# A change to a kernel

A Trainium2 kernel in Tile. Each change is traced through the code before it is run; then its result is given, and at the end why.

## The inputs

From the reference program:

~~~python
D_MODEL = 1024
BATCH = 1
SEQ = 512
DEPTH = 2
GRID_W = 64
CTX_LEN = 256
N_MOD = 9
EPS = 1e-6
D_FF = int(round(8 * D_MODEL / 3 / 256)) * 256
HEAD_DIM = 64
GROUP_WIDTH = D_MODEL // 4
MIX_WIDTH = 4 * GROUP_WIDTH
RET_HEADS = GROUP_WIDTH // HEAD_DIM
RET_QK_DIM = HEAD_DIM
RET_V_DIM = HEAD_DIM
RET_CHUNK = 128
RET_THETA = 10000.0
FNET_GROUPS = GROUP_WIDTH // HEAD_DIM
FNET_GROUP_DIM = HEAD_DIM
ATT_Q_HEADS = GROUP_WIDTH // HEAD_DIM
ATT_KV_HEADS = ATT_Q_HEADS // 2
ATT_GROUP = ATT_Q_HEADS // ATT_KV_HEADS
ATT_QBLOCK = 128
ROPE_THETA = 10000.0
GM_GROUPS = GROUP_WIDTH // HEAD_DIM
GM_GROUP_DIM = HEAD_DIM
GM_CHUNK = 128
PROJ_WIDTHS = (RET_HEADS * RET_QK_DIM, RET_HEADS * RET_QK_DIM, RET_HEADS * RET_V_DIM, RET_HEADS * RET_V_DIM,
               FNET_GROUPS * FNET_GROUP_DIM,
               ATT_Q_HEADS * HEAD_DIM, ATT_KV_HEADS * HEAD_DIM, ATT_KV_HEADS * HEAD_DIM,
               GM_GROUPS * GM_GROUP_DIM, GM_GROUPS * GM_GROUP_DIM)
~~~

The reference program's inputs, by name, type and shape:

~~~text
x: float32 [1, 512, 1024]
c: float32 [1, 1024]
ctx: float32 [1, 256, 1024]
c_ctx: float32 [1024]
ada_w: float32 [2, 1024, 9216]
ada_b: float32 [2, 9216]
norm_ffn1: float32 [2, 1024]
ffn1_w_gu: float32 [2, 1024, 5632]
ffn1_w_down: float32 [2, 2816, 1024]
norm_mix: float32 [2, 1024]
w_in: float32 [2, 1024, 2304]
ret_log_decay_fwd: float32 [2, 4]
ret_log_decay_bwd: float32 [2, 4]
ret_norm: float32 [2, 256]
att_q_norm: float32 [2, 64]
att_k_norm: float32 [2, 64]
gmlp_norm: float32 [2, 256]
gmlp_w_s: float32 [2, 4, 128, 128]
gmlp_b_s: float32 [2, 4, 128]
w_out: float32 [2, 1024, 1024]
norm_ffn2: float32 [2, 1024]
ffn2_w_gu: float32 [2, 1024, 5632]
ffn2_w_down: float32 [2, 2816, 1024]
final_norm: float32 [1024]
~~~

## The kernel

This version passes the check below. Parts that the changes do not touch are left out, as marked.

~~~python
import math
import numpy as np
import concourse.bass as bass
import concourse.tile as tile
from concourse import mybir
from concourse.masks import make_identity
F32 = mybir.dt.float32
F32R = mybir.dt.float32r
AF = mybir.ActivationFunctionType
ALU = mybir.AluOpType
AX = mybir.AxisListType
P = 128
D = 1024
KT = 8
# ... lines 15 to 17 left out
DFF = 2816
# ... lines 19 to 22 left out
SEGA, SEGB = [(2, 4), (4,), (4,), (4,), (4,)], [(2,), (4,), (4,), (4,), (4,), (4,)]
LAT = (0, 512, 0)
CTXC = (512, 256, 1)
# ... lines 26 to 44 left out
        self.tiles = {}
        self.rings = {}
        self.live = set()
        self.last = {}
# ... lines 49 to 51 left out
        self.last[ap.tensor.name] = 1e12
        self.tiles[ap.tensor.name] = [np.full(m, base), np.zeros(m, np.int8), np.full(m, base), np.zeros(m, np.int8)]
# ... lines 54 to 114 left out
class Kernel:
# ... lines 116 to 119 left out
        self.tc, self.nc, self.I, self.out = tc, tc.nc, I, out
# ... lines 121 to 125 left out
        self.A = Eng(self, tc.nc.scalar, 2, 88.0, 1.2, 93.0)
        self.G = Eng(self, tc.nc.gpsimd, 3, 100.0, 0.42, 0.0)
# ... lines 128 to 131 left out
        self.mcols = [16, 0]
        self.ulive = 0
        self.nready = {}
# ... lines 135 to 137 left out
    def spawn(self, gen, prio):
        self.tasks.append([prio, self.t, gen])
        self.tasks.sort(key=lambda x: x[0])
# ... lines 141 to 175 left out
    def at(self, *aps):
        return self.rdy(*aps) - self.SC
    def vidle(self, slack=0.0):
        return lambda: self.V.t <= self.t + slack
    def any2(self, op, out, a, b):
        n = _free(out)
        if any(x.tensor.name in self.T.rings["b"] for x in (a, b)):
            return self.V(op, out, a, b)
        v = max(self.V.t, self.t) + self.V.fixed + n / self.V.rate
        g = max(self.G.t, self.t) + self.G.fixed + n / self.G.rate
        return (self.V if v <= g else self.G)(op, out, a, b)
# ... lines 187 to 229 left out
    def alloc(self, pool, tag, shape, dt, bufs, hold=False):
# ... lines 231 to 234 left out
        T = self.T
        ring = T.rings.setdefault(tag, [])
# ... lines 237 to 249 left out
    def room(self, tag, bufs, k, slack):
        T = self.T
        ring = T.rings.setdefault(tag, [])
# ... lines 253 to 269 left out
    def tw(self, k=1, dts=None):
        yield from self.room("t", self.NTMP, k, self.ST)
        return [self.alloc("t", "t", [P, 512], dt, self.NTMP, True) for dt in (dts or [F32] * k)]
# ... lines 273 to 276 left out
    def uget(self, shape, dt=F32):
        yield (lambda: self.ulive < self.NU)
        return self.u(shape, dt)
# ... lines 280 to 285 left out
    def uf(self, *tiles):
        self.ulive -= len(tiles)
        self.dead(*tiles)
    def dead(self, *tiles):
        for x in tiles:
            self.T.live.remove(x.tensor.name)
# ... lines 292 to 303 left out
    def split_t(self, hi, lo, src):
        yield self.at(src)
        self.A("copy", hi, src)
        yield self.at(hi)
        self.any2("tensor_sub", lo, src, f32v(hi))
# ... lines 309 to 352 left out
    def w_sums(self):
        for k, pair in self.units:
            q = 512 // k
            for st in (1, 2, 4, 3):
                for n, (ra, rb, j1, j2, j6) in pair:
# ... lines 358 to 362 left out
                    yield self.at(a, b)
                    yield (lambda: self.G.t <= self.t + 300.0)
                    self.G(op, out, a, b)
                    self.sdone.add((n, st))
    def getp(self, key):
        j = self.pnext
        assert self.pieces[j][0] == key, (self.pieces[j][0], key)
        self.pnext += 1
        self.force = j + 1
        yield (lambda: j in self.wt)
        return self.wt.pop(j)
    def relp(self, *ws):
        self.dead(*ws)
        self.nrel += len(ws)
    def wplan(self):
        I = self.I
# ... lines 379 to 395 left out
        def ffn(l, which):
            wgu = I["ffn%d_w_gu" % which][l]
            wd = I["ffn%d_w_down" % which][l]
            f = 0
            for ns in self.segs(l, which):
                for i in range(f, f + sum(ns), 2):
                    rr = []
                    for kh in range(2):
                        for h in range(2):
                            c0 = h * DFF + i * P
                            rr.append(raw([(grid(4), rows(wgu[kh * 512:(kh + 1) * 512, c0:c0 + 2 * P]))]))
                    if i == 0:
                        for x in range(2):
                            for kh in range(2):
                                for h in range(2):
                                    piece(("s", l, which, x, kh, h), rr[2 * kh + h], grid(4, x * P, x * P + P), x == 1)
                        continue
                    unit(4, rr, ((1, 0, 0, 0, False), (2, 1, 0, 0, False), (6, 0, 0, 2, False), (5, 0, 1, 1, False),
                                 (7, 0, 0, 3, True), (3, 1, 0, 4, False), (4, 1, 1, 0, True)), ("u", l, which, i))
                for n in ns:
                    if self.fast(l, which, n, f):
                        rr = [raw([(grid(2), rows(wd[(f + 2 * kh) * P:(f + 2 * kh + 2) * P, dh * 512:dh * 512 + 512]))]) for kh in range(2) for dh in range(2)]
                        unit(2, rr, ((1, 0, 0, 0, False), (2, 1, 0, 0, False), (6, 0, 0, 2, False), (5, 0, 1, 1, False),
                                     (3, 1, 0, 4, False), (7, 0, 0, 3, True), (4, 1, 1, 0, True)), ("dw", l, which, f))
                    else:
                        w = 512 // n
                        for d0 in range(0, D, 2 * w):
                            r = raw([(grid(n), rows(wd[f * P:(f + n) * P, d0:d0 + 2 * w]))])
                            for i in range(2):
                                piece(("down", l, which, f, d0 + i * w), r, grid(n, i * w, i * w + w), i == 1)
                    f += n
        def win(l, name, cols):
            for q in range(2):
                parts = []
                off = 0
                for c0, n in cols:
                    parts.append((grid(4, off, off + n), rows(I["w_in"][l, q * 512:(q + 1) * 512, c0:c0 + n])))
# ... lines 433 to 436 left out
        def wout(l, secs):
            for d0 in range(0, D, 256):
                r = raw([((lambda t, i=i: t[:, i * 512:(i + 1) * 512].rearrange("p (k c) -> p k c", k=2)),
                          rows(I["w_out"][l, x * 256:(x + 1) * 256, d0:d0 + 256])) for i, x in enumerate(secs)])
# ... lines 441 to 452 left out
        for l in range(2):
            ffn(l, 1)
            win(l, "qk0", [(0, 128), (256, 128)])
            win(l, "rv", [(512, 256)])
            win(l, "qk1", [(128, 128), (384, 128)])
            win(l, "rg", [(768, 256)])
            win(l, "gu", [(1792, 256)])
            win(l, "gv", [(2048, 256)])
            win(l, "f", [(1024, 256)])
            win(l, "aq", [(1280, 256)])
            win(l, "akv", [(1536, 256)])
            wout(l, (3, 0))
            dft(l)
            wout(l, (1, 2))
            ffn(l, 2)
# ... lines 468 to 474 stand in the diff
        self.ident = ct([P, P], "ident")
        make_identity(nc, self.ident)
        self.mhalf = ct([P, 8], "mhalf")
        nc.vector.memset(self.mhalf, -0.5)
        cvr, r0, r1 = yield from self.tw(3)
        self.rows = [r0, r1]
# ... lines 481 to 522 left out
        ps = yield from self.bank()
# ... lines 524 to 529 left out
        acc = []
        for _ in range(4):
            x = yield from self.bank()
            acc.append(x)
        def ada0(q):
            self.mm(acc[q % 4][0:2, :], self.cs[:, q // 4, :], blocks[q // 3][:, (q % 3) * 512:(q % 3 + 1) * 512], q < 4, q >= 28)
        for cc in START[:2]:
            self.spawn(self.norm_sq(cc), 0)
        for kt in range(KT):
# ... lines 539 to 546 left out
        self.uf(*xs)
# ... lines 548 to 559 left out
        for cc in START[:2]:
# ... lines 561 to 564 left out
        self.uf(*blocks)
        def ctx_task():
            yield self.rdy(*xc)
            self.spawn(self.norm_sq(CTXC), 0)
            for kt in range(KT):
# ... lines 570 to 572 left out
                yield self.at(ps[:, 0:256])
# ... lines 574 to 576 left out
            self.uf(*xc)
# ... lines 578 to 585 left out
        mrow = yield from self.tw(4)
        for j in range(4):
            (self.A if j % 2 else self.V)("copy" if j % 2 else "tensor_copy", mrow[j][0:2], acc[j][0:2, :])
        self.dead(*acc)
        ps = yield from self.bank()
# ... lines 591 to 595 left out
    def setup_late(self):
        yield self.t + 100000.0
        I = self.I
        ct = self.ct
        self.lg = ct([P, 2, 2, 4], "lg")
        for l in range(2):
            for i, nm in enumerate(("ret_log_decay_fwd", "ret_log_decay_bwd")):
                self.dma(self.lg[:, l, i, :], I[nm][l][None, :].to_broadcast([P, 4]), True)
        self.bs = ct([P, 2, 4], "bs")
        bsr, = yield from self.tw()
# ... lines 606 to 612 left out
        ps = yield from self.bank()
# ... lines 614 to 616 left out
    def mix_constants(self, l):
        I = self.I
        m = yield from self.uget([P, 1536])
# ... lines 620 to 628 left out
        for i, nm in enumerate(("att_q_norm", "att_k_norm")):
# ... lines 630 to 632 left out
        self.G("memset", self.bones, 0.0)
        self.G("memset", self.bones[0:64, 0:64], 1.0 / 64)
        self.G("memset", self.bones[64:128, 64:128], 1.0 / 64)
        self.flags.add(("mc", l))
        m2 = yield from self.uget([P, 1536])
# ... lines 638 to 643 left out
        ps = yield from self.bank()
        for g in range(4):
            self.tr(ps[:, g * P:(g + 1) * P], ws[:, g * P:(g + 1) * P])
        yield self.at(ps)
        self.A("copy", self.wsT.rearrange("p g i -> p (g i)"), ps)
        self.dead(ps)
        self.flags.add(("ws", l))
    def ada(self, l, chunks):
        I = self.I
        subs = []
        for a, b in chunks:
            m = a + min(3, b - a)
            subs += [(a, m, a, b)] + ([(m, b, a, b)] if m < b else [])
        steps = [(si, kt) for si in range(len(subs)) for kt in range(KT)]
        own = self.ct([P, 2, 384], "adaraw")
        acc = self.ct([P, 2, 384], "adaacc")
        free = [own[:, i] for i in range(2)]
        loaded, pend = [], []
        def load():
            extra, more = None, []
            for si, kt in steps:
                while True:
                    if extra is None and self.spare and self.ulive < self.NU:
                        extra = self.u([P, 1536])
                        more += [extra[:, i * 384:(i + 1) * 384] for i in range(4)]
                    if extra is not None and not self.spare and len(more) == 4:
                        self.uf(extra)
# ... lines 671 to 673 left out
                    yield (lambda: free or more and self.spare or (self.spare and self.ulive < self.NU if extra is None else not self.spare and len(more) == 4))
# ... lines 675 to 678 left out
            if extra is not None:
                yield (lambda: len(more) == 4)
                self.uf(extra)
        def add(acc, y):
            y = y[:, :acc.shape[-1]]
            yield self.at(y)
            self.G("tensor_add", acc, acc, y)
# ... lines 686 to 688 left out
        R = None
        for si, kt in steps:
            a, b, c0, c1 = subs[si]
# ... lines 692 to 696 left out
            for s in range(2):
                yield self.rdy(v)
                yield (lambda: self.V.t <= self.t + sl or s and kt and self.A.t <= self.t and self.G.t <= self.t + sl)
                if self.V.t > self.t + sl:
                    y, = yield from self.tw()
                    self.A("activation", y[:, :w], v, AF.Copy, scale=self.cs[:, kt, s:s + 1])
                    pend.append(y)
                    self.spawn(add(acc[:, s, :w], y), 4)
                elif kt == 0:
                    self.V("tensor_scalar", acc[:, s, :w], v, self.cs[:, kt, s:s + 1], None, op0=ALU.mult)
                else:
                    self.V("scalar_tensor_tensor", acc[:, s, :w], v, self.cs[:, kt, s:s + 1], acc[:, s, :w], op0=ALU.mult, op1=ALU.add)
# ... lines 709 to 712 left out
            n = c1 - c0
            if a == c0:
                R = self.ct([P, 2, 24], "adaR", bufs=1)
            o = (a - c0) * 4
            T, = yield from self.tw()
            for s in range(2):
                yield self.vidle(sl)
                self.V("transpose", T[:, :w], acc[:, s, :w])
                yield self.vidle(sl)
                r = self.V("tensor_reduce", R[:, s, o:o + w // 32], T[:, :w].rearrange("p (b i) -> p b i", i=32), axis=AX.X, op=ALU.add)
            self.dead(T)
            if b < c1:
# ... lines 725 to 727 left out
            for q in range(4):
                self.mm(ps[:, 0:2 * n].rearrange("p (s j) -> p s j", s=2), self.sel[:, 96 - 32 * q:224 - 32 * q],
                        R[:, :, :4 * n].rearrange("p s (j q) -> p s j q", q=4)[:, :, :, q], q == 0, q == 3)
            self.V("tensor_tensor", self.M[l][:, :, c0:c1], ps[:, 0:2 * n].rearrange("p (s j) -> p s j", s=2),
                   self.vec[l][:, None, c0:c1].to_broadcast([P, 2, n]), op=ALU.add)
            self.dead(ps)
            self.mcols[l] = c1
    def mod_ab(self, l, i, voff):
        assert self.mcols[l] >= 8 * (3 * i + 2)
        A = self.ct([P, 2, KT], "modA", bufs=2)
# ... lines 738 to 741 left out
    def mod_g(self, l, i, f):
        assert self.mcols[l] >= 8 * (3 * i + 3)
        G = self.ct([P, 2, KT], "modG", bufs=2)
        self.V("tensor_scalar", G, self.M[l][:, :, 8 * (3 * i + 2):8 * (3 * i + 3)], f, None, op0=ALU.mult)
        return G
    def norm_sq(self, cc):
        t0, n, _ = cc
        self.hcnt[cc] = 0
# ... lines 750 to 755 stand in the diff
            h = self.H[:, kt, t0:t0 + n]
            yield self.at(h)
# ... lines 758 to 772 stand in the diff
        yield self.nready.pop(cc)
        n = cc[1]
        nt = n // P
        ps = yield from self.bank()
        acc = self.nacc[cc]
        for t in range(nt):
            self.tr(ps[:, t * P:(t + 1) * P], acc[:, t * P:(t + 1) * P])
        self.dead(acc)
# ... lines 781 to 784 left out
    def rsqrt(self, ms, f):
# ... lines 786 to 789 left out
        r = self.G("tensor_tensor", rs[:, :nt], e[:, :nt], self.mhalf[:, :nt], op=ALU.pow, cost=290.0 + 170 * nt)
        return rs, r
    def norm_task(self, cc, A, B):
        t0, n, s = cc
        nt = n // P
        if cc not in self.nrs:
            yield from self.norm_r(cc)
        rs, r = self.nrs.pop(cc)
        yield r
        pb = yield from self.bank()
        for t in range(nt):
# ... lines 801 to 814 stand in the diff
                if kt == KT - 1:
                    self.dead(pb)
            if 0 < kt <= KT:
                k, dst = todo[kt - 1]
                for hi, lo, x in dst:
                    self.A("activation", x, x, AF.Identity, bias=B[:, s, k:k + 1])
                    self.A("copy", hi, x)
            if kt > 1:
# ... lines 823 to 831 stand in the diff
        self.xt = {}
        self.tq = tq
        self.R = {} if tq else None
        self.b12 = False
        self.spawn(self.x_task(), 0)
        if tq:
            self.spawn(self.t_task(), 1)
    def x_task(self):
        if self.R is None:
# ... lines 841 to 843 left out
        else:
            for th in range(2):
                for kh in range(2):
                    hi, lo = yield from self.ugets(2, [P, 4, self.tq], F32R)
                    x = yield from self.uget([P, 4, self.tq])
                    self.xt[kh, th] = (hi, lo, x)
    def xthere(self, cc):
        if self.R is None:
            return len(self.xt) == 4
        return (1, (cc[0] + cc[1] - 1) // self.tq) in self.xt
    def xdst(self, cc, kt):
        t0, n, _ = cc
        if self.R is None:
# ... lines 857 to 864 left out
    def x(self, kt, t0, n):
        if self.R is None:
# ... lines 867 to 876 left out
    def t_task(self):
        yield (lambda: len(self.xt) == 4)
        tq = self.tq
        T = {}
# ... lines 881 to 883 left out
        for j in range(4):
            yield (lambda: min(self.xfull.values()) > 4 + j)
            a, c = yield from self.tw(2)
            a, c = a[:, :tq], c[:, :tq]
            yield self.at(x12[:, j], x11[:, j])
            self.any2("tensor_sub", a, x12[:, j], x11[:, j])
            yield self.at(x22[:, j])
            self.any2("tensor_sub", c, x22[:, j], x12[:, j])
            yield self.at(a)
            self.any2("tensor_sub", x22[:, j], x22[:, j], a)
            yield from self.split_t(T["T1"][0][:, j], T["T1"][1][:, j], a)
            yield self.at(x22[:, j], x21[:, j])
            self.any2("tensor_sub", x21[:, j], x21[:, j], x22[:, j])
            yield from self.split_t(T["T3"][0][:, j], T["T3"][1][:, j], c)
            self.dead(a, c)
        self.uf(x11, x12)
        self.R.update(T)
        R = self.R
        for nm, k in (("11", (0, 0)), ("21", (1, 0)), ("22", (1, 1))):
            R[nm] = self.xt[k][:2]
        yield (lambda: self.b12)
        self.uf(*self.xt[0, 1][:2])
        for nm, x in (("T2", x22), ("T4", x21)):
            hi, lo = yield from self.ugets(2, [P, 4, tq], F32R)
            for j in range(0, 4, 2):
                yield from self.split_t(hi[:, j:j + 2], lo[:, j:j + 2], x[:, j:j + 2])
            R[nm] = (hi, lo)
            self.uf(x)
    def hid_task(self, g, u, hd, f, th, tq, done):
# ... lines 913 to 916 left out
        elif banks:
            s, = yield from self.tw()
# ... lines 919 to 921 left out
        gv, uv = g[:, :tq] if banks else sv, u[:, :tq]
        yield self.at(gv)
        self.A("activation", sv, gv, AF.Silu)
        if banks:
            self.dead(g)
        yield self.at(sv, uv)
        self.any2("tensor_mul", sv, sv, uv)
        self.dead(u)
        if not quarters:
            yield from self.split_t(hd[:, 0, th * tq:(th + 1) * tq], hd[:, 1, th * tq:(th + 1) * tq], sv)
            self.dead(s)
        done.add((f, th))
    def hid_tiles(self, quick, f, hid):
        if not quick or f == 0:
            x = yield from (self.uget([P, 4, self.tq]) if quick else self.uget([P, 2, TOK], F32R))
            hid.append(x)
        return hid[-1]
    def first_pair(self, l, which, hid, done, quick):
        tq = self.tq
        W, hds = {}, []
        for th in range(2):
            for f in range(2):
                if th == 0:
                    for kh in range(2):
                        for h in range(2):
                            W[f, kh, h] = yield from self.getp(("s", l, which, f, kh, h))
# ... lines 948 to 969 left out
        A, V = self.A, self.V
# ... lines 971 to 1034 left out
    def hid_sums(self, h, dn, tq, R):
# ... lines 1036 to 1057 left out
        for f in range(2):
            yield self.at(b22[:, f], b11[:, f])
            self.any2("tensor_sub", t2[f][:, :tq], b22[:, f], b11[:, f])
        yield from wait(1, (1, 0))
        yield from self.split_t(s21[:, 0, 1], s21[:, 1, 1], b21[:, 1])
        R["21"] = s21
        yield from put("T2", lambda f: t2[f][:, :tq])
        for f in range(2):
            self.any2("tensor_sub", b21[:, f], b21[:, f], t2[f][:, :tq])
# ... lines 1067 to 1069 left out
        self.any2("tensor_sub", b12, b22, b12)
        yield from put("T3", lambda f: b12[:, f])
        self.uf(h[0])
        yield from put("T4", lambda f: b21[:, f])
        self.uf(h[1])
    def down_fast(self, l, which, f, h, dn, tq, G, R):
        banks = {}
        V = self.V
        def upd(ps, kt, th):
            for s, (a, b) in enumerate(((th * tq, min(SEQ, th * tq + tq)), (max(SEQ, th * tq), th * tq + tq))):
                if a < b:
                    x = self.H[:, kt, a:b]
                    V("scalar_tensor_tensor", x, ps[:, a - th * tq:b - th * tq], G[:, s, kt:kt + 1], x, op0=ALU.mult, op1=ALU.add)
        for no, nm, bank, start, end, to in ((1, "11", "b", True, False, (0, 0)), (2, "21", "a", True, True, (0, 0)), (6, "T2", "b", False, False, (0, 1)),
                                             (5, "T1", "c", True, False, (2, 1)), (3, "22", "c", False, True, (0, 1)),
                                             (7, "T3", "b", False, False, (2, 1)), (4, "T4", "b", False, True, (2, 0))):
            for dh in range(2):
                w = yield from self.getp(("dw", l, which, f, no, dh))
                yield (lambda: nm in R)
                s = R[nm]
# ... lines 1090 to 1103 left out
                self.relp(w)
            self.uf(s)
    def ffn(self, l, which, chunks, last_chunks, next_norm):
        f = 0
        G = None
        segs = self.segs(l, which)
        tq = self.tq
        self.spare = True
        for si, ns in enumerate(segs):
            last = si == len(segs) - 1
            groups, i = [], f
            for n in ns:
                hid, done, sums, quick = [], [], {}, self.fast(l, which, n, i)
                if quick:
                    self.spawn(self.hid_sums(hid, done, tq, sums), 1)
                for i in range(i, i + n, 2):
                    self.spare = i + 4 - f <= 4
                    yield from (self.pair(l, which, i, hid, done, quick) if i else self.first_pair(l, which, hid, done, quick))
                i += 2
                groups.append((n, quick, hid, done, sums))
            if G is None:
                need = 24 if which == 1 else 72
                yield (lambda: self.mcols[l] >= need)
                G = self.mod_g(l, 0 if which == 1 else 2, 0.5)
            for n, quick, hid, done, sums in groups:
                if quick:
                    yield from self.down_fast(l, which, f, hid, done, tq, G, sums)
# ... lines 1131 to 1133 left out
                if not last:
                    for kt in range(KT):
                        if kt * P % w == 0:
                            W = yield from self.getp(("down", l, which, f, kt * P))
                        for cc in chunks:
                            yield from self.down(W, n, w, kt, cc, tq, hid, done, G)
                        if (kt + 1) * P % w == 0:
                            self.relp(W)
                else:
                    for hi, lo in self.R.values():
                        self.uf(hi, lo)
                    if which == 1:
                        self.spawn(self.mix_constants(l), 3)
                    Ws = []
                    for kt in range(0, KT, w // P):
                        x = yield from self.getp(("down", l, which, f, kt * P))
                        Ws.append(x)
                    self.spare = False
                    for ci, cc in enumerate(last_chunks):
                        self.spawn(self.norm_sq(cc), 0)
                        yield
                        for kt in range(KT):
                            yield from self.down(Ws[kt * P // w], n, w, kt, cc, tq, hid, done, G)
                            self.hcnt[cc] = kt + 1
                            if ci == len(last_chunks) - 1 and (kt + 1) * P % w == 0:
                                self.relp(Ws[kt * P // w])
                        next_norm(cc)
                self.uf(*hid)
                f += n
    def down(self, W, n, w, kt, cc, tq, hid, done, G):
        t0, nn, s = cc
        ps = yield from self.bank()
        wh, wl = [W[:, x].rearrange("p (f c) -> p f c", f=n)[:, :, kt * P % w:kt * P % w + P] for x in range(2)]
# ... lines 1167 to 1169 left out
            r = self.rdy(hid[i][:, 1, t0:t0 + nn])
            if r > self.t:
                yield r
            self.mm3(ps[:, :nn], (wh[:, i, :], wl[:, i, :]), (hid[i][:, 0, t0:t0 + nn], hid[i][:, 1, t0:t0 + nn]), i == 0, i == n - 1)
            if i % 2:
                yield
        h = self.H[:, kt, t0:t0 + nn]
# ... lines 1177 to 1202 stand in the diff
    def rope(self, dst, src, cos, sin, nh, a, b):
        nt = src.shape[1]
        cb = cos[:, :, None, :].to_broadcast([P, nt, nh, 32])
        sb = sin[:, :, None, :].to_broadcast([P, nt, nh, 32])
        n = nt * nh * 64
        av = a[:, :n].rearrange("p (t h s c) -> p t h s c", t=nt, h=nh, s=2)
        bv = b[:, :n].rearrange("p (t h s c) -> p t h s c", t=nt, h=nh, s=2)
# ... lines 1210 to 1222 left out
    def turn_task(self, jobs, dsts, flag, tok):
        for pieces, (hi, lo) in zip(jobs, dsts):
            yield self.rdy(*pieces)
            ps = yield from self.bank()
            for i, x in enumerate(pieces):
                self.tr(ps[:, i * P:(i + 1) * P], x)
            n = len(pieces) * P
            yield from self.split_t(hi[:, tok:tok + n], lo[:, tok:tok + n], ps[:, :n])
            self.dead(ps)
        self.count[flag] = self.count.get(flag, 0) + len(jobs[0])
    def ret_qk(self, p):
        def epi(t, bank, ps):
            yield (lambda: ("mc", self.layer) in self.flags)
            y, a, b = yield from self.tw(3)
            yield self.at(bank)
            yield self.vidle(self.SE)
            yv = y.rearrange("p (t c) -> p t c", t=2)
            self.rope(lambda tt: yv[:, tt].rearrange("p (h s c) -> p h s c", h=4, s=2), ps.rearrange("p t (h s c) -> p t h s c", h=4, s=2),
                      self.rrope[:, t:t + 2, 0, :], self.rrope[:, t:t + 2, 1, :], 4, a, b)
            self.dead(bank, a, b)
            self.spawn(task(t, y, yv), 1)
        def task(t, y, yv):
            yield from self.turn_task([[yv[:, i, 0:128] for i in range(2)], [yv[:, i, 128:256] for i in range(2)]],
                                      [(self.rq[p][:, 0, :], self.rq[p][:, 1, :]), (self.rk[p][:, 0, :], self.rk[p][:, 1, :])],
                                      ("rqk", p), t * P)
            self.dead(y)
        return epi
    def decay(self, l, h, D):
        lgf, nlgb = self.lg[:, l, 0, h:h + 1], self.nlg[:, l, 1, h:h + 1]
        e, e2, e3 = yield from self.tw(3)
        self.G("iota", D[:, 0:896], pattern=[[1, 896]], base=-384, channel_multiplier=-1, allow_small_or_imprecise_dtypes=True, cost=1570.0)
        mid = D[:, 384:512]
        self.G("tensor_scalar", e[:, 0:128], mid, 0.0, nlgb, op0=ALU.min, op1=ALU.mult, cost=790.0)
        self.G("tensor_scalar", e[:, 128:256], mid, 0.0, lgf, op0=ALU.max, op1=ALU.mult, cost=790.0)
        r = self.G("tensor_add", e[:, 0:128], e[:, 0:128], e[:, 128:256])
# ... lines 1258 to 1266 left out
        self.G("affine_select", out=mid, in_=mid, pattern=[[1, 128]], compare_op=ALU.not_equal, fill=2.0, base=0, channel_multiplier=-1, cost=250.0)
        self.G("tensor_add", D[:, 896:1216], D[:, 896:1216], e2[:, :320])
        self.G("tensor_add", D[:, 1216:1536], D[:, 1216:1536], e3[:, :320])
        self.dead(e, e2, e3)
    def ret_core(self, l, p):
# ... lines 1272 to 1274 left out
        for i in range(2):
            x = yield from self.uget([P, 1536])
# ... lines 1277 to 1279 left out
        if p == 0:
            self.ro = yield from self.uget([P, 2, TOK])
            self.flags.add(("rD", l))
        yield (lambda: self.count.get(("rqk", p), 0) == 6 and self.count.get("rv", 0) == 6)
        q, k = self.rq[p], self.rk[p]
        yield self.rdy(q, k, self.rv[p], Dn[0])
# ... lines 1286 to 1288 left out
        def soft(ps, nq, D, w0, t, ok):
            sd, sh, sl = t
            yield self.at(ps[:, :nq])
            self.V("scalar_tensor_tensor", sd[:, :nq], ps[:, :nq], 0.125, D[:, w0:w0 + nq], op0=ALU.mult, op1=ALU.mult)
            self.dead(ps)
            yield from self.split_t(sh[:, :nq], sl[:, :nq], sd[:, :nq])
            self.dead(sd)
            ok.append(True)
        for i in range(2):
# ... lines 1298 to 1301 left out
            for q0, nq, keys in parts:
                po = None
                pend = []
                for ki in range(len(keys) + 2):
                    if ki < len(keys):
                        kt = keys[ki]
                        t = yield from self.tw(3, [F32, F32R, F32R])
# ... lines 1309 to 1317 left out
                    if len(pend) > 2 or ki >= len(keys) and pend:
                        kj, kt, t, ok = pend.pop(0)
                        if po is None:
# ... lines 1321 to 1334 left out
    def ret_norm(self, l):
# ... lines 1336 to 1338 left out
        def one(p, t0, n):
# ... lines 1340 to 1348 left out
            sq, = yield from self.tw()
# ... lines 1350 to 1375 left out
        todo = [(p, t0, n) for p in range(2) for t0, n, _ in ([LAT, CTXC] if l == 0 else [LAT])]
        for x in todo:
            self.spawn(one(*x), 2)
    def att_qk(self, l, which):
        nh = 4 if which == 0 else 2
        n = 2 * nh * 64
        def epi(t, bank, ps):
# ... lines 1383 to 1387 left out
            x, sq = yield from self.tw(2)
# ... lines 1389 to 1434 left out
    def att_core(self, l):
# ... lines 1436 to 1438 left out
        groups = [(0, 768), (2, 768)] + ([(4, 256)] if l == 0 else [])
        its = [(t0, nk, h) for t0, nk in groups for h in range(4)]
# ... lines 1441 to 1505 left out
        def av():
            for it, (t0, nk, h) in enumerate(its):
                n = nk // P
                yield (lambda: done["r"][it] == 2 * n)
                kv = h // 2
                hi, lo = pta[2 * (it % 2)], pta[2 * (it % 2) + 1]
                tiles = list(range(6)) if nk == 768 else [4, 5]
                yield self.rdy(lo[:, 0:n])
                po = yield from self.bank()
                for i, kt in enumerate(tiles):
                    self.mmv(po[:, :256], self.av[:, kt, kv], hi[:, i, :], lo[:, i, :], i == 0, i == n - 1)
# ... lines 1517 to 1519 left out
                if h % 2 == 0:
                    ao, = yield from self.tw()
                self.spawn(fin(it, ao, po), 1)
            self.uf(*self.aq, self.ak, self.av)
        def fin(it, ao, po):
# ... lines 1525 to 1529 left out
            if h % 2:
                yield (lambda: 2 in self.mix)
                tt = slice(t0 * P, (t0 + 2) * P)
                yield from self.split_t(self.mix[2][0][:, h // 2, tt], self.mix[2][1][:, h // 2, tt], ao[:, :256])
                self.dead(ao)
                done["g"] = done.get("g", 0) + 1
                if done["g"] == len(its) // 2:
                    self.uf(*pa, *pta)
# ... lines 1538 to 1544 left out
    def gm_core(self, l):
        tiles = 6 if l == 0 else 4
        yield (lambda: self.count.get("gv", 0) == tiles and self.count.get("gu", 0) == tiles and ("ws", l) in self.flags)
        yield self.rdy(self.gv[:, 0:tiles], self.gu[:, 0:tiles])
        for g in range(4):
            ps = yield from self.bank()
            self.mm(ps[:, :tiles * 64].rearrange("p (t c) -> p t c", c=64), self.wsT[:, g, :], self.gv[:, 0:tiles, g * 64:(g + 1) * 64], True, True)
            z = self.gu[:, 0:tiles, g * 64:(g + 1) * 64]
            yield self.at(ps[:, :tiles * 64])
            self.V("scalar_tensor_tensor", z, ps[:, :tiles * 64].rearrange("p (t c) -> p t c", c=64), self.bs[:, l, g:g + 1], z,
# ... lines 1555 to 1557 left out
        self.uf(self.gv, self.mc2)
        self.mix[3] = yield from self.ugets(2, [P, 2, TOK], F32R)
        yield self.rdy(self.gu[:, 0:tiles])
        for e in range(2):
            for t0, n, _ in ([LAT, CTXC] if l == 0 else [LAT]):
                ps = yield from self.bank()
                for i in range(n // P):
                    self.tr(ps[:, i * P:(i + 1) * P], self.gu[:, t0 // P + i, e * P:(e + 1) * P])
                yield from self.split_t(self.mix[3][0][:, e, t0:t0 + n], self.mix[3][1][:, e, t0:t0 + n], ps[:, :n])
                self.dead(ps)
        self.uf(self.gu)
        self.flags.add(("mix", l, 3))
    def four_tail(self, l):
        self.mix[1] = yield from self.ugets(2, [P, 2, TOK], F32R)
        for e in range(2):
            for t0, n, _ in ([LAT, CTXC] if l == 0 else [LAT]):
# ... lines 1574 to 1577 left out
                yield from self.split_t(self.mix[1][0][:, e, t0:t0 + n], self.mix[1][1][:, e, t0:t0 + n], ps[:, :n])
                self.dead(ps)
        self.uf(*self.fT, self.mc)
        self.flags.add(("mix", l, 1))
    def wout(self, l, secs, chunks, G, norm=None):
        def one(W, kt, cc):
            t0, n, c = cc
            ps = yield from self.bank()
            wh, wl = [W[:, x].rearrange("p (j c) -> p j c", j=4) for x in range(2)]
# ... lines 1587 to 1595 left out
            self.V("scalar_tensor_tensor", h, ps[:, :n], G[:, c, kt:kt + 1], h, op0=ALU.mult, op1=ALU.add)
            self.dead(ps)
        if norm is None:
            for kt in range(KT):
                W = yield from self.getp(("out", l, secs, kt))
                for cc in chunks:
                    yield from one(W, kt, cc)
                self.relp(W)
        else:
            Ws = []
            for kt in range(KT):
                W = yield from self.getp(("out", l, secs, kt))
                Ws.append(W)
            for ci, cc in enumerate(chunks):
                self.spawn(self.norm_sq(cc), 0)
                yield
                for kt in range(KT):
                    yield from one(Ws[kt], kt, cc)
                    self.hcnt[cc] = kt + 1
                    if ci == len(chunks) - 1:
                        self.relp(Ws[kt])
                norm(cc)
        self.uf(*self.mix[secs[0]], *self.mix[secs[1]])
    def mixing(self, l, norm):
# ... lines 1620 to 1645 stand in the diff
        W = []
        for q in range(4):
            w = yield from self.getp(("in", l, "rg", q))
            W.append(w.rearrange("p s (k c) -> p s k c", k=2))
        for t0, n, _ in ([LAT, CTXC] if l == 0 else [LAT]):
            for j in range(2):
                ps = yield from self.bank()
                for kt in range(KT):
                    w = W[kt // 2][:, :, kt % 2, j * P:(j + 1) * P]
# ... lines 1655 to 1658 left out
        self.relp(*W)
        self.flags.add(("rg", l))
        self.gu = yield from self.uget([P, 6, 256])
        def epi_gu(t, bank, ps):
            yield self.at(bank)
            self.A("activation", self.gu[:, t:t + 2, :], ps, AF.Gelu_apprx_tanh)
            self.dead(bank)
            self.count["gu"] = self.count.get("gu", 0) + 2
        def epi_gv(t, bank, ps):
            x, = yield from self.tw()
            xv = x.rearrange("p (t c) -> p t c", t=2)
            yield self.at(bank)
            self.A("activation", xv, ps, AF.Gelu_apprx_tanh)
            self.dead(bank)
            yield self.at(x)
            mv = self.ct([P, 2, 2], "mv", bufs=4)
            for i in range(2):
                st = self.ct([P, 6], "bnst", bufs=4)
                self.V("bn_stats", st, xv[:, i, :])
                self.V("bn_aggr", mv[:, i, :], st)
            rs, r = self.rsqrt(mv[:, 0:2, 1], 1.0)
            yield r - self.SC
            for i in range(2):
                self.V("tensor_scalar", xv[:, i, :], xv[:, i, :], mv[:, i, 0:1], rs[:, i:i + 1], op0=ALU.subtract, op1=ALU.mult)
# ... lines 1683 to 1704 stand in the diff
        chunks = [LAT, CTXC] if l == 0 else [LAT]
        yield (lambda: ("mix", l, 3) in self.flags and ("mix", l, 0) in self.flags)
        yield from self.wout(l, (3, 0), chunks, G)
        self.fT = yield from self.ugets(2, [P, 2, TOK])
        yield (lambda: self.count.get("f", 0) == len(lat) * 2)
        for s in range(2):
            ps = []
# ... lines 1712 to 1714 left out
            for k in range(4):
                W = yield from self.getp(("dft", l, s, k))
                for e in range(2):
                    es = slice(e * P, (e + 1) * P)
                    self.mm3(ps[e], (fh[:, k, es], fl[:, k, es]), (W[:, 0], W[:, 1]), k == 0, k == 3)
                    yield
                self.relp(W)
# ... lines 1722 to 1724 left out
        if l == 0:
            for s in range(2):
                W = yield from self.getp(("dftx", l, s))
                w = W.rearrange("p s (k c) -> p s k c", k=2)
# ... lines 1729 to 1734 left out
                self.relp(W)
                self.A("copy", self.fT[s][:, :, 512:768], ps.rearrange("p (e c) -> p e c", e=2))
                self.dead(ps)
        self.uf(fh, fl)
        self.spawn(self.four_tail(l), 2)
        yield (lambda: ("mix", l, 1) in self.flags and ("mix", l, 2) in self.flags)
        yield from self.wout(l, (1, 2), [HALF0, HALF1, CTXC][:3 - l], G, norm)
# ... lines 1742 to 1748 left out
        for cc in START[:2]:
# ... lines 1750 to 1773 left out
    def final(self, cc):
        t0, n, _ = cc
        yield from self.norm_r(cc)
        rs, r = self.nrs.pop(cc)
        for t in range(n // P):
            o = yield from self.uget([P, 1024])
            ts = slice(t0 + t * P, t0 + (t + 1) * P)
            for j in range(2):
                ps = yield from self.bank()
                g, = yield from self.tw()
# ... lines 1784 to 1791 left out
            self.uf(o)
def build(tc, I, out, stop=None):
# ... lines 1794 to 1799 left out
        pools["ps"] = ctx.enter_context(tc.tile_pool(name="ps", bufs=1, space=bass.MemoryType.PSUM))
# ... lines 1801 to 1838 left out
    arrays, I = {}, {}
# ... lines 1840 to 1843 left out
        I[name] = nc.dram_tensor("in_%s_dram" % name, a.shape, mybir.dt.from_np(a.dtype), kind="ExternalInput").ap()
# ... lines 1845 to 1849 left out
~~~

## The check

Each version is built for the chip and then run in the instruction-level simulator with its race detector on. The run must end, and the outputs must be finite and agree with the reference within bounds. A version can fail by a data race, a semaphore race, a deadlock, NaN or inf, wrong values, a read of memory that it has not written, or a refusal by the build. The simulator fills memory that was never written with NaN and refuses most reads of bytes that still belong to an earlier tile. Tile gives a tile its slot at its first write; tiles of one tag take their slots in the order in which the code first writes them, while other ready work may be reordered; a deadlock over slots is found when the kernel is built.

## Change 1, to the kernel above

~~~diff
--- before.py
+++ after.py
@@ -468,7 +468,7 @@
     def fast(self, l, which, n, f):
         return n == 4 and f + n < NF and (l, which) != (1, 2)
     def segs(self, l, which):
-        return SEGA if (l, which) == (0, 1) else SEGB
+        return SEGA if l == 0 else SEGB
     def setup(self):
         nc, I = self.nc, self.I
         ct = self.ct
@@ -655,6 +655,7 @@
             m = a + min(3, b - a)
             subs += [(a, m, a, b)] + ([(m, b, a, b)] if m < b else [])
         steps = [(si, kt) for si in range(len(subs)) for kt in range(KT)]
+        yield (lambda: l == 0 or self.mcols[0] == 72)
         own = self.ct([P, 2, 384], "adaraw")
         acc = self.ct([P, 2, 384], "adaacc")
         free = [own[:, i] for i in range(2)]
@@ -750,6 +751,7 @@
         self.nready.pop(cc, None)
         yield from self.room("nacc", 2, 1, 1e9)
         acc = self.alloc("c", "nacc", [P, 384], F32, 2, True)
+        sq = yield from self.tw(2)
         prev = None
         for kt in range(KT):
             yield (lambda: self.hcnt[cc] > kt)
@@ -758,15 +760,14 @@
             if kt == 0:
                 self.A("activation", acc[:, :n], h, AF.Square)
                 continue
-            s, = yield from self.tw()
-            self.A("activation", s[:, :n], h, AF.Square)
+            s = sq[kt % 2][:, :n]
+            self.A("activation", s, h, AF.Square)
             if prev is not None:
-                self.G("tensor_add", acc[:, :n], acc[:, :n], prev[:, :n])
-                self.dead(prev)
+                self.G("tensor_add", acc[:, :n], acc[:, :n], prev)
             prev = s
-        yield self.at(prev[:, :n])
-        self.nready[cc] = self.G("tensor_add", acc[:, :n], acc[:, :n], prev[:, :n])
-        self.dead(prev)
+        yield self.at(prev)
+        self.nready[cc] = self.any2("tensor_add", acc[:, :n], acc[:, :n], prev)
+        self.dead(*sq)
         self.nacc[cc] = acc
     def norm_r(self, cc):
         yield (lambda: cc in self.nready)
@@ -801,14 +802,16 @@
             self.mm(pb[:, t * P:(t + 1) * P], rs[:, t:t + 1].to_broadcast([P, P]), self.ident, True, True)
         yield (lambda: self.xthere(cc))
         todo = []
+        ring = None
+        if self.R is None:
+            ring = yield from self.uget([P, 6, 256])
         for kt in range(KT + 2):
             yield self.vidle(self.SN)
             if kt < KT:
                 dst = []
                 for c0, c1, hi, lo, x in self.xdst(cc, kt):
                     if x is None:
-                        x, = yield from self.tw()
-                        x = x[:, :c1 - c0]
+                        x = ring[:, kt % 6, :]
                     self.V("scalar_tensor_tensor", x, self.H[:, kt, t0 + c0:t0 + c1], A[:, s, kt:kt + 1], pb[:, c0:c1], op0=ALU.mult, op1=ALU.mult)
                     dst.append((hi, lo, x))
                 todo.append((kt, dst))
@@ -823,9 +826,9 @@
                 k, dst = todo[kt - 2]
                 for hi, lo, x in dst:
                     self.any2("tensor_sub", lo, x, f32v(hi))
-                    if self.R is None:
-                        self.dead(x)
                 self.xdone[cc] = self.xfull[cc] = k + 1
+        if ring is not None:
+            self.uf(ring)
     def new_x(self, parts, tq=0):
         self.xdone = {cc: 0 for cc in parts}
         self.xfull = {cc: 0 for cc in parts}
@@ -1177,26 +1180,30 @@
         self.V("scalar_tensor_tensor", h, ps[:, :nn], G[:, s, kt:kt + 1], h, op0=ALU.mult, op1=ALU.add)
         self.dead(ps)
         yield
-    def proj(self, l, name, groups, epi, first=False):
-        W = []
-        for q in range(4):
-            w = yield from self.getp(("in", l, name, q))
-            W.append(w.rearrange("p s (k c) -> p s k c", k=2))
-        for gi, tiles in enumerate(groups):
+    def proj(self, l, todo, first=False):
+        W = {}
+        last = {name: i for i, (name, epi, t0) in enumerate(todo)}
+        for n, (name, epi, t0) in enumerate(todo):
+            if name not in W:
+                W[name] = []
+                for q in range(4):
+                    w = yield from self.getp(("in", l, name, q))
+                    W[name].append(w)
             yield (lambda: self.epis < 3)
             ps = yield from self.bank()
-            for i, t in enumerate(tiles):
+            for i in range(2):
+                t = t0 + i
                 for kt in range(KT):
                     if first:
                         yield from self.xwait((t * P, P), kt)
-                    w = W[kt // 2][:, :, kt % 2]
+                    w = W[name][kt // 2].rearrange("p s (k c) -> p s k c", k=2)[:, :, kt % 2]
                     self.mm3(ps[:, i * 256:(i + 1) * 256], self.x(kt, t * P, P), (w[:, 0], w[:, 1]), kt == 0, kt == KT - 1)
                     if kt % 2:
-                        if gi == len(groups) - 1 and i == 1:
-                            self.relp(W[kt // 2])
+                        if last[name] == n and i == 1:
+                            self.relp(W[name][kt // 2])
                         yield
             self.epis += 1
-            self.spawn(self.epi_task(epi, tiles[0], ps), 1)
+            self.spawn(self.epi_task(epi, t0, ps), 1)
     def epi_task(self, epi, t, ps):
         yield from epi(t, ps, ps.rearrange("p (t c) -> p t c", t=2))
         self.epis -= 1
@@ -1620,26 +1627,27 @@
         self.count, self.mix = {}, {}
         self.epis = self.attn = 0
         self.layer = l
-        every = [[0, 1], [2, 3], [4, 5]]
+        every = [0, 2, 4]
         lat = every if l == 0 else every[:2]
         G = self.mod_g(l, 1, 1.0)
         self.rq, self.rk, self.rv = {}, {}, {}
+        def epi_v(t, bank, ps):
+            for i in range(2):
+                v = self.rv[i][:, t:t + 2]
+                yield from self.split_t(v[:, :, :, 0], v[:, :, :, 1], ps[:, :, i * P:(i + 1) * P].rearrange("p t (h c) -> p t h c", h=2))
+            self.dead(bank)
+            self.count["rv"] = self.count.get("rv", 0) + 2
         for p in range(2):
-            if p == 1:
-                for i in range(2):
-                    self.rv[i] = yield from self.uget([P, 6, 2, 2, 64], F32R)
-                def epi_v(t, bank, ps):
-                    for i in range(2):
-                        v = self.rv[i][:, t:t + 2]
-                        yield from self.split_t(v[:, :, :, 0], v[:, :, :, 1], ps[:, :, i * P:(i + 1) * P].rearrange("p t (h c) -> p t h c", h=2))
-                    self.dead(bank)
-                    self.count["rv"] = self.count.get("rv", 0) + 2
-                yield from self.proj(l, "rv", every, epi_v)
             self.rq[p] = yield from self.uget([P, 2, TOK], F32R)
             self.rk[p] = yield from self.uget([P, 2, TOK], F32R)
             if p == 0:
                 self.spawn(self.ret_core(l, 0), 2)
-            yield from self.proj(l, "qk%d" % p, every, self.ret_qk(p), p == 0)
+                for i in range(2):
+                    self.rv[i] = yield from self.uget([P, 6, 2, 2, 64], F32R)
+                qk = self.ret_qk(0)
+                yield from self.proj(l, [("qk0", qk, 0), ("qk0", qk, 2), ("rv", epi_v, 0), ("rv", epi_v, 2), ("qk0", qk, 4), ("rv", epi_v, 4)], True)
+            else:
+                yield from self.proj(l, [("qk1", self.ret_qk(1), t) for t in every])
         self.rgate = yield from self.uget([P, 2, TOK])
         self.spawn(self.ret_core(l, 1), 2)
         self.spawn(self.ret_norm(l), 2)
@@ -1683,22 +1691,24 @@
             self.V("tensor_tensor", self.gv[:, t:t + 2, :], xv, self.ggm[:, None, :].to_broadcast([P, 2, 256]), op=ALU.mult)
             self.dead(x)
             self.count["gv"] = self.count.get("gv", 0) + 2
-        yield from self.proj(l, "gu", lat, epi_gu)
+        yield from self.proj(l, [("gu", epi_gu, t) for t in lat])
         self.gv = yield from self.uget([P, 6, 256])
         self.spawn(self.gm_core(l), 2)
-        yield from self.proj(l, "gv", lat, epi_gv)
+        yield from self.proj(l, [("gv", epi_gv, t) for t in lat])
         fh = yield from self.uget([P, 6, 256], F32R)
         fl = yield from self.uget([P, 6, 256], F32R)
         def epi_f(t, bank, ps):
             yield from self.split_t(fh[:, t:t + 2, :], fl[:, t:t + 2, :], ps)
             self.dead(bank)
             self.count["f"] = self.count.get("f", 0) + 2
-        yield from self.proj(l, "f", lat, epi_f)
+        yield from self.proj(l, [("f", epi_f, t) for t in lat])
         self.aq = yield from self.ugets(2, [P, 2, TOK], F32R)
-        yield from self.proj(l, "aq", lat, self.att_qk(l, 0))
+        qk = self.att_qk(l, 0)
+        yield from self.proj(l, [("aq", qk, t) for t in lat])
         self.ak = yield from self.uget([P, 2, TOK], F32R)
         self.av = yield from self.uget([P, 6, 2, 2, 64], F32R)
-        yield from self.proj(l, "akv", every, self.att_qk(l, 1))
+        kv = self.att_qk(l, 1)
+        yield from self.proj(l, [("akv", kv, t) for t in every])
         for k in range(4):
             self.uf(*self.xt[k])
         self.spawn(self.att_core(l), 2)
~~~

### Trace

1. Inventory, in diff order.
   - `segs`: (0,2) now gets SEGA. Touches the weight plan, the FFN segments, `u` and `t` tiles.
   - `ada`: new wait on `self.mcols[0] == 72` before `adaraw` and `adaacc`.
   - `norm_sq`: two `t` tiles held for the whole run, used alternately; the last add may go to V or G.
   - `norm_task`: one `u` tile `[P, 6, 256]` replaces a `t` tile per kt when `self.R is None`.
   - `proj`: takes a todo list; weights kept per name in a dict.
   - `mixing`: qk0 and rv interleaved, `rv` tiles taken earlier; other calls rewritten.

2. `segs`. SEGA sums to 6+4+4+4+4 = 22 and SEGB to 2+5·4 = 22; DFF/P = 2816/128 = 22. Do plan and consumer still agree? Both `wplan.ffn` and `ffn` iterate `self.segs(l, which)`. For (0,2), segment 0 is (2,4). The plan emits "s" pieces at i=0, units at i=2 and i=4, "down" pieces for n=2, then "dw" units for f=2. The consumer runs `first_pair` at i=0, `pair` at 2 and 4, then the groups in order: n=2 not quick, n=4 quick at f=2. The variable `i` runs 0, then `i += 2` gives 2, then 2 and 4, then 6. The last segment has f=18, and `f + n < NF` fails on 22 (taking NF as 22, its line is left out), so it is plain in both places. The keys match, and `getp` asserts them.

3. Does (0,2) with SEGA need more `u` tiles than there are? (0,1) already runs this shape: the R tiles, two hid tiles for n=2, the [P,4,tq] tiles for n=4, and the sums. At (0,2) the mixing tiles are gone: `wout` ends with `self.uf(*self.mix[...])`, `proj` users free `xt`, and att, gm and four free theirs. The `ada` extra goes back once `not self.spare and len(more) == 4`. `spare` is True at i=0 (4 <= 4) and False at i=2 (6 <= 4 is false). The load is that of (0,1), so no new peak.

4. `ada`. Can the new wait never be met? `mcols` starts [16, 0], and each finished chunk sets `self.mcols[l] = c1`. M[0] has 9·8 = 72 columns, and (0,2) already waits for `mcols[0] >= 72`, so layer 0 must reach 72 in any run that ends. The new predicate only depends on layer 0, which for l == 0 passes at once. The spawning lines of `ada` are left out, so whether something asserts on `mcols[1]` too early cannot be seen; `mod_ab` has an assert. A residual risk, not a finding. Starting `adaraw` later only separates the two users of that tag.

5. `norm_sq` arithmetic. kt=0: acc = h0². kt=1: s = sq[1], prev None. kt=2: s = sq[0] is written by A, G adds sq[1]. kt=3: A writes sq[1], after the G read of it in program order. Middle trip kt=4: A writes sq[0], G adds sq[1] (h3). kt=7: s = sq[1], G adds sq[0] (h6). After the loop, prev = sq[1] (h7) is added. Terms 1 to 7 are each added once. A rewriting sq[1] at kt=3 against the G read at kt=2 is a tracked write-after-read on one tile, so a semaphore is generated.

6. Slot order: sq[1] is first written before sq[0]. Could that close a slot cycle? A slot is given at first write. At the write of sq[0], every `t` tile that is not live has all its accesses earlier in code order, and live ones number at most NTMP including sq[0], so a slot comes free without needing anything later. `self.dead(*sq)` stands after the last read, and it takes the two full tiles, whose names were put in `live` by the hold.

7. Final add: `any2("tensor_add", acc, acc, prev)` may choose V. Both operands are fp32 SBUF tiles starting at partition 0, legal on either engine, with no differing quadrants. Both calls return the time used by `yield self.nready.pop(cc)`. The earlier G adds into acc are ordered with V by the tracked dependency.

8. Does holding two temporaries while waiting on `hcnt` starve its own producer? In `ffn` last and in `wout` with norm, `down` and `one` show no `tw`. `down` depends on `hid_task`, which takes at most one `t` tile and releases it. In `setup`, up to two norm_sq hold 4, and the kt loop feeding them is partly left out. `ret_core` asks for 3 per key with up to three pending sets, so NTMP is not tiny. `mrow` takes 4 later, and norm_sq ends by itself once hcnt has reached 8. No circular wait shows; the NTMP value is left out.

9. `norm_task` ring. Slot kt%6: V writes at kt, A reads and rewrites at kt+1, the subtraction reads at kt+2. kt=6 reuses slot 0, whose last read was issued at trip 2; kt=7 reuses slot 1, read at trip 3. The width is now fixed at 256 where it was `c1 - c0`. Are the chunks that wide with R None? `wout(..., [HALF0, HALF1, CTXC])` and CTXC = (512, 256, 1) point to 256. START chunks reach 384 (the `nacc` width), but they feed the tq form with R set. The definitions of HALF0 and `xdst` lie in left-out lines; xt has four pairs for 8 kt, thus one destination per kt, so one ring slot per kt is enough. The last subtraction is at trip 9, and `self.uf(ring)` follows the loop.

10. `u` budget at mixing. Holders while x is not finished, at most: xt 8, rq and rk 2, rv 2 (now early), two D tiles, `ro` 1, mix constants 2, giving 17, plus a ring. Could the last norm_task wait for a ring that never comes? It would need NU of 17 or less. The FFN phase with T tiles holds xt as (hi, lo, x)·4 = 12, plus T1 and T3 pairs 4 = 16, plus hid tiles. Down_fast holds R with 7 pairs = 14, hid 2, and at least some sums. So NU must be about 18 or more for the kernel above. One ring is then always obtainable, and rings come back one after another. The later phase (17 plus rq1 and rk1 = 19) is unchanged in kind. NU itself is left out; the margin is thin but positive.

11. `proj` hand run, p=0. last = {qk0: 4, rv: 5}. n=0 fetches qk0 q 0..3. n=1 reuses them. n=2 fetches rv 0..3, so 8 pieces are held. n=4, i=1 releases qk0 at kt 1,3,5,7; n=5 releases rv. The plan order is qk0, rv, qk1, rg, matching. Does the ring hold 8? In the last FFN segment w = 128, so `Ws` already holds 8, and `wout` with norm holds 8. The releases follow plan order. Each `relp` comes after the last `mm3` on that piece.

12. Names. W[name] stores raw tiles, rearranged at use to [P,2,2,256]; `relp` takes the tile. `epi_v` is defined before use, and `self.rv[0]`, `self.rv[1]` are obtained before `proj` runs. rv with `first` True waits by `xwait` for tiles 0..5. t0 in 0,2,4 covers tokens 0..767, each pair into `ps[:, 0:256]` and `ps[:, 256:512]`. Counts: rqk 3·2 = 6, rv 3·2 = 6, gu and gv 6 or 4 by `lat`, f `len(lat) * 2`. All meet the waits.

13. Start flags inside a bank: each mm3 group i=0 completes its kt loop before i=1 starts. The Trainium skill's PSUM page says `first_mm` clears the bits of the whole bank, not the data. Group 0 is already complete when group 1 clears, so its sums stay, and the shape is that of the removed code.

14. Weighing. No printed line yields a fault. The riskiest new access is the ring slice `ring[:, kt % 6, :]`, closed by the `kt - 2` subtraction being issued before the sixth-later write, and by 256-token chunks. Residual risks are slot starvation over `u` or `t` and an early `mcols[1]` assert, all in left-out lines. The forecast is a pass.

Verdict before the run: it passes the check (chance of passing: 83 in 100).

### Result

The version passed the check.

## Why change 1 passed

A near version deadlocked:

~~~text
DeadlockException: Deadlock detected!
Tile adaraw_10276 (needed by I-10279, InstDMACopy from kernel.py::293) is waiting for a slot of tag 'adaraw' (without tag= or offset=, a tile's tag is its name) of pool 'c' (bufs=1); all of that tag's slots are held by adaraw_375.
If the tiles on a line above must be live at the same time, raise bufs= for their tag or give some of them another tag.
  line 1855, in kernel: with tile.TileContext(nc) as tc:
~~~

From that version to this one:

~~~diff
--- before.py
+++ after.py
@@ -656,4 +656,5 @@
             subs += [(a, m, a, b)] + ([(m, b, a, b)] if m < b else [])
         steps = [(si, kt) for si in range(len(subs)) for kt in range(KT)]
+        yield (lambda: l == 0 or self.mcols[0] == 72)
         own = self.ct([P, 2, 384], "adaraw")
         acc = self.ct([P, 2, 384], "adaacc")
~~~

The likeliest place to break was the pair of `adaraw` and `adaacc` tiles in `ada`. Both come from `self.ct` with no `bufs=` argument, and the message gives pool `c`, tag `adaraw`, `bufs=1`. Tiles of one tag are first written in code order, and a second `ada` that takes `adaraw` while the first still has loads or adds to emit puts its first write ahead of those accesses in the written order, which `tc.manual_schedule()` around the build keeps on each engine. The slot is freed only after the last of them.

The line that prevents this is `yield (lambda: l == 0 or self.mcols[0] == 72)`, placed before `own = self.ct(...)`. `self.mcols[l] = c1` is set only after a chunk's last use of `acc`, and 72 is layer 0's final value, so layer 1 takes its tiles after layer 0's last emitted access.

The near version lacks only this line. Its build stopped with `adaraw_10276`, needed by DMA I-10279, waiting for the slot held by `adaraw_375`. That the two tiles belong to layers 1 and 0 is likely; the message names no layer. Which later access closes the cycle is not named either. The deciding rule, slot at first write in code order with one slot per tag, comes from the message and the statement of the check; it leads to a deadlock here because `tc.manual_schedule()` around the build holds each engine to the written order, so the older tile's later accesses cannot go first. No program came out, so nothing would reach a chip.

The trace in hindsight. The forecast was right, but step 4, which met the deciding line, did not see what it prevents. It said starting later "only separates the two users of that tag"; the true fact is that this separation is what avoids the slot deadlock on one slot.

Step 14 ranks "the ring slice `ring[:, kt % 6, :]`" as the riskiest new access; the near run shows that the greater risk lay in the one-slot `adaraw` tile, which is not a new access and which the ranking leaves out.

Steps 2, 8, 9, 10 and 11 leaned on left-out lines or inference: NF, NTMP, the widths in `xdst`, NU and the weight-ring depth. Step 10's "about 18 or more" is an estimate. The pass settles the doubts about `u` and `t` starvation, and about an assert on `mcols[1]`, for this build.

To carry over. Under `tc.manual_schedule()`, when a generator task that takes tiles from a one-slot tag can run for two layers, check that the second takes its tile only after the first has emitted its last access, and treat an added wait at that spot as the line that decides slot deadlock.
